# A change to a kernel

A Trainium2 kernel in raw Bass. Each change is traced through the code before it is run; then its result is given, and at the end why.

## The inputs

From the reference program:

~~~python
D_MODEL = 1024
BATCH = 1
SEQ = 512
DEPTH = 2
CHUNK = 64
N_META = 16
META_PAD = CHUNK - N_META
N_A_LAYERS = DEPTH // 2
N_B_LAYERS = DEPTH - N_A_LAYERS
ROPE_THETA = 10000.0
NORM_EPS = 1e-6
NEG_INF = -1e30
RET_HEADS = 4
RET_QK_DIM = D_MODEL // RET_HEADS
RET_V_DIM = 2 * RET_QK_DIM
RET_QK_WIDTH = RET_HEADS * RET_QK_DIM
RET_VAL_WIDTH = RET_HEADS * RET_V_DIM
RET_IN_WIDTH = 2 * RET_QK_WIDTH + 2 * RET_VAL_WIDTH
SWA_HEAD_DIM = 64
SWA_Q_HEADS = D_MODEL // SWA_HEAD_DIM
SWA_KV_HEADS = 4
SWA_GROUP = SWA_Q_HEADS // SWA_KV_HEADS
SWA_WINDOW = 128
WINDOW_CHUNKS = SWA_WINDOW // CHUNK
KV_WIDTH = SWA_KV_HEADS * SWA_HEAD_DIM
N_GROUPS = 4
EXPERTS_PER_GROUP = 4
N_EXPERTS = N_GROUPS * EXPERTS_PER_GROUP
EXPERT_FF = 256
TOP_K_INNER = 2
kernel_name = "yoco_retention_swa_sink_hier_moe"
_drawn_inputs = setup_inputs
def setup_inputs(seed: int = 0) -> dict:
    key = jax.random.key(seed)
    ks = jax.random.split(key, 24)
    f32 = jnp.float32
    def nrm(k, shape, fan_in):
        return jax.random.normal(k, shape, f32) * (fan_in ** -0.5)
    def gain(k, shape):
        return 1.0 + 0.02 * jax.random.normal(k, shape, f32)
    return {
        "x": jax.random.normal(ks[0], (BATCH, SEQ, D_MODEL), f32),
        "meta_tokens": jax.random.normal(ks[1], (N_META, D_MODEL), f32),
        "ret_norm": gain(ks[2], (N_A_LAYERS, D_MODEL)),
        "ret_w_in": nrm(ks[3], (N_A_LAYERS, D_MODEL, RET_IN_WIDTH), D_MODEL),
        "ret_w_out": nrm(ks[4], (N_A_LAYERS, RET_VAL_WIDTH, D_MODEL), RET_VAL_WIDTH),
        "kv_norm": gain(ks[5], (D_MODEL,)),
        "kv_w": nrm(ks[6], (D_MODEL, 2 * KV_WIDTH), D_MODEL),
        "kv_b": 0.02 * jax.random.normal(ks[7], (2 * KV_WIDTH,), f32),
        "swa_norm": gain(ks[8], (N_B_LAYERS, D_MODEL)),
        "swa_w_q": nrm(ks[9], (N_B_LAYERS, D_MODEL, SWA_Q_HEADS * SWA_HEAD_DIM), D_MODEL),
        "swa_b_q": 0.02 * jax.random.normal(ks[10], (N_B_LAYERS, SWA_Q_HEADS * SWA_HEAD_DIM), f32),
        "swa_sinks": 0.5 * jax.random.normal(ks[11], (N_B_LAYERS, SWA_Q_HEADS), f32),
        "swa_w_o": nrm(ks[12], (N_B_LAYERS, SWA_Q_HEADS * SWA_HEAD_DIM, D_MODEL), SWA_Q_HEADS * SWA_HEAD_DIM),
        "swa_b_o": 0.02 * jax.random.normal(ks[13], (N_B_LAYERS, D_MODEL), f32),
        "moe_norm": gain(ks[14], (DEPTH, D_MODEL)),
        "moe_w_group": nrm(ks[15], (DEPTH, D_MODEL, N_GROUPS), D_MODEL),
        "moe_w_router": nrm(ks[16], (DEPTH, D_MODEL, N_EXPERTS), D_MODEL),
        "moe_w_gate": nrm(ks[17], (DEPTH, N_EXPERTS, D_MODEL, EXPERT_FF), D_MODEL),
        "moe_w_up": nrm(ks[18], (DEPTH, N_EXPERTS, D_MODEL, EXPERT_FF), D_MODEL),
        "moe_w_down": nrm(ks[19], (DEPTH, N_EXPERTS, EXPERT_FF, D_MODEL), EXPERT_FF),
        "final_norm": gain(ks[20], (D_MODEL,)),
    }
def setup_inputs(seed=0):
    import zlib
    import numpy as np
    out = dict(_drawn_inputs(seed))
    spreads = {}
    factors = {'kv_norm': 6.954,
     'swa_norm': 7.414,
     'swa_b_q': 5.684,
     'swa_sinks': 8.0,
     'final_norm': 8.7,
     'kv_b': 3.83,
     'swa_b_o': 8.0}
    for name, (base, spread) in spreads.items():
        noise = np.random.default_rng([zlib.crc32(name.encode()), seed]).standard_normal(out[name].shape)
        drawn = base * np.exp(spread * noise) if base else spread * noise
        out[name] = __import__('jax').numpy.asarray(drawn.astype(out[name].dtype))
    for name, factor in factors.items():
        out[name] = (out[name] * factor).astype(out[name].dtype)
    return out
~~~

## The kernel

This version passes the check below. Parts that the changes do not touch are left out, as marked.

~~~python
import numpy as np
from contextlib import ExitStack
import concourse.bass as bass
from concourse import mybir
D = 1024
KT = D // 128
SEQ, N_META, CHUNK = 512, 16, 64
POS = N_META + SEQ
NT = SEQ // 128
META = NT
HALF = POS // 2
HEADS, QK, VD = 4, 256, 512
# ... lines 13 to 36 left out
def pass_of(kind, j):
    return next(p for p, units in enumerate(PASSES) if (kind, j) in units)
# ... lines 39 to 42 left out
def row_groups(k):
    groups, at = [], 0
    for kind in ("single", "pair"):
        units = [j for name, j in PASSES[k] if name == kind]
        if units:
            w, first = width(kind), units[0] * width(kind) + (SINGLES if kind == "single" else 0)
            groups.append((slice(at, at + w * len(units)), slice(first, first + w * len(units))))
            at += w * len(units)
    return groups
# ... lines 52 to 69 left out
def tables():
# ... lines 71 to 82 left out
    c[N_META:, C_VALID + META] = 0.0
# ... lines 84 to 99 left out
    for t in range(5):
        pos = np.arange(128, dtype=f) + (0 if t == META else N_META + 128 * t)
# ... lines 102 to 116 left out
        self.full, self.free = full, free
# ... lines 118 to 128 left out
    def bank(self, name):
        return self.at[name][0]
    def wait_free(self, eng, name, i=0):
# ... lines 132 to 134 left out
    def wait_full(self, eng, name, i=0):
        b, n, per = self.at[name]
        eng.wait_ge(self.full[b], i * per + (n + 1))
    def wait_read(self, eng, name, i=0):
# ... lines 139 to 142 left out
        self.eng, self.sem, self.n, self.i, self.per, self.off = eng, sem, 0, None, 0, 0
# ... lines 144 to 161 left out
def build(nc, a, out):
    F, I, R = mybir.dt.float32, mybir.dt.int32, mybir.dt.float32r
# ... lines 164 to 166 left out
    with ctx:
# ... lines 168 to 171 left out
        def col0(t):
            return 0 if t == META else N_META + 128 * t
        def rows(t):
            return N_META if t == META else 128
# ... lines 176 to 178 left out
        G_RET, G_KV, G_SWA, G_MOE = 0, 1, 2, (3, 4)
# ... lines 180 to 185 left out
        ps = ctx.enter_context(nc.psum_tensor("ps", [128, 8, 512], F))
# ... lines 187 to 193 left out
        ring_r, xT_r = (sb(n + "_r", shape, R) for n, shape in shared[:2])
# ... lines 195 to 248 left out
        w_hi = [pieces(ring_r[:, 2]), pieces(w_hi_b[:, :])]
        cv = Carve()
        gu_arena = cv(2, KT * 512)
        down_arena = cv(5, 2, D)
        yo = cv(2, D)
        logit_f = arena[:, cv.at:cv.at + POS]
        th, hid1, hid = cv(2, FF), cv(FF), cv(2, FF)
        hidT = cv(2, 128)
        next_junk = arena[:, cv.at - 1536:cv.at - 1536 + D]
        cv.at = 22048
        first_junk = arena[:, cv.at:cv.at + D]
        SMALL = 1884
        small = cv(SMALL)
        lg = small[:, SMALL - 100:SMALL].rearrange("p (t e) -> p t e", t=5)
        moe_junk = [first_junk, yo[:, 0, :]]
        x_words = xT[:, :, :].rearrange("p k c -> p (k c)")
        xg = x_words[:, 0:2 * D].rearrange("p (n c) -> p n c", n=2)
        one_hot = xg[:, 1, 0:640].rearrange("p (t s) -> p t s", t=5)
        xgT = x_words[:, 2 * D:4 * D].rearrange("p (n k c) -> p n k c", n=2, k=KT)
        cv.at = 5 * D + KT * POS
        gat_at = {0: 14336, 1: 16384, 2: 27392, 3: 10240}
        gat = [(x_words[:, 0:2 * D] if t == META else arena[:, gat_at[t]:gat_at[t] + 2 * D]).rearrange("p (n c) -> p n c", n=2)
               for t in range(5)]
        late_w = short[:, 0:POS]
        cv.at = 23932
        xn = cv(5, D)
        gu_rows = arena[:, 23932:23932 + KT * 512]
        cv = Carve()
        xn1 = cv(5, D)
        xTk = cv(KT, POS)
        kX = cv(KV_HEADS, NT, 256)
        PT = arena[:, cv.at:cv.at + 4 * 512].rearrange("p (n q) -> p n q", n=4)
        kr, kA, kB = cv(2, 4, 128), cv(4, 64), cv(4, 64)
        kvs = cv(2, 512)
        V, VX = cv(5, 256), cv(NT, 256)
        qs, qA, qr = cv(D), cv(D), cv(D)
        qT1, oT1 = cv(KT, 128), cv(KT, 128)
        stab = cv(NST)
        sink_b, mx, nmx, es, sx, sm, rc = (cv(16) for _ in range(7))
        kvb, qb, bo = cv(512), cv(D), cv(D)
        P = arena[:, 0:16 * 256].rearrange("p (h k) -> p h k", h=16)
        wo_b = arena[:, 5 * D:5 * D + KT * 512].rearrange("p (k n) -> p k n", k=KT)
        cv = Carve()
        fo = cv(NT, D)
        fin_g = cv(D)
        slot_rows = nc.dram_tensor("slot_rows", (SLOTS, D), F).ap()
        slot_out = nc.dram_tensor("slot_out", (LATE, D), F).ap()
        full = [sem(f"bank_full{b}") for b in range(8)]
        free = [sem(f"bank_free{b}") for b in range(8)]
        fl = Fills(full, free)
        kv_in, o_in, q_in = sem("w_kv_in"), sem("w_o_in"), [sem(f"w_q_in{c}") for c in range(2)]
        x_in = [sem(f"x_in_{t}") for t in range(5)]
        piece_in = [[sem(f"w_piece_in{n}_{m}") for m in range(4)] for n in range(2)]
        hi_made, lo_made, x_hi_made, x_lo_made, y_hi_made, y_split = (sem(n) for n in (
            "w_hi_made", "w_lo_made", "x_hi_made", "x_lo_made", "y_hi_made", "y_split"))
        short_made = sem("short_tile_made")
        o_summed, sq_summed = sem("outputs_summed"), sem("squares_summed")
# ... lines 306 to 312 stand in the diff
        norm_plan("n0_", TILES5)
        def head_plan(z, rounds):
            names = ("Q1", "Q2", "K1", "K2", "MU", "V01", "V23", "V4", "S0", "S12", "S34", "VAR",
                     "G0", "G1", "G2", "G3", "O0", "O1", "O2", "O3")
            fl.phase([(x + z, (A, B, C, E)[n % 4]) for n, x in enumerate(names)
                      if z != "a" or x not in ("MU", "VAR")], rounds)
        head_plan("a", 1)
        head_plan("r", HEADS - 2)
        head_plan("s", 1)
        fl.phase([("MUt", A), ("VARt", A), ("W0_01", B), ("W0_23", C), ("W0_4", E),
                  ("W1_01", A), ("W1_23", B), ("W1_4", C)])
        t_blocks, t_blocks_end = {}, {}
        def moe_plan(l):
            fl.phase([(f"m{l}_{t}", 2 * (n % 2)) for n, t in enumerate(MOE_TILES[l])])
            fl.phase([(f"LT{l}_{t}", 4 + n % 2) for n, t in enumerate(MOE_TILES[l])])
            fl.phase([(f"LG{l}", 6), (f"RK{l}", 2), (f"X0_{l}", 0)])
            t_blocks[l] = list(fl.total)
            for b in (0, 5, 6, 7):
                fl.total[b] += ROUNDS
            for b in (2, 3):
                fl.total[b] += ROUNDS // 2
            fl.phase([(f"OT{l}_{t}", 4) for t in MOE_TILES[l]])
            t_blocks_end[l] = list(fl.total)
            fl.phase([(f"LC{l}_{t}", (0, 2, 4, 6, 0)[n]) for n, t in enumerate(TILES5[l:])])
        moe_plan(0)
        fl.phase([(f"n1_{t}", (2, 2, 0, 2, 0)[n]) for n, t in enumerate(TILES5)])
        fl.phase([(f"KV{t}", (4, 5, 6, 7, 4)[n]) for n, t in enumerate(TILES5)])
        fl.phase([("Qa0", 0), ("Qb0", 1)])
        fl.phase([(f"KT{t}", (2, 3, 5, 6, 7)[n]) for n, t in enumerate(TILES5)])
        t_kv = list(fl.total)
        plan = [("QT0", 0)]
        for t in range(NT):
            plan += [(f"S{t}_{p}", p % 6) for p in range(8)]
            if t == NT - 1:
                plan += [(f"WO{t - 1}", 6)]
            if t + 1 < NT:
                plan += [(f"Qa{t + 1}", 6), (f"Qb{t + 1}", 7)]
            plan += [(f"AV{t}_0", 6), (f"AV{t}_1", 7)] + [(f"PT{t}_{n}", n % 4) for n in range(8)]
            if t + 1 < NT:
                plan += [(f"QT{t + 1}", 0)]
            if t != NT - 2:
                plan += [(f"WO{t}", 4)]
        fl.phase(plan)
        t_swa = list(fl.total)
        moe_plan(1)
        def all_read(eng, totals):
            for b in range(8):
                if totals[b]:
                    eng.wait_ge(free[b], totals[b])
        def pair(b):
            return ps[:, b:b + 2, 0:HALF]
        def halves(ap):
            return ap.rearrange("p (g c) -> p g c", g=2)
        def sigs(names, tag):
            return {n: sem(f"{n}{tag}") for n in names.split()}
        nrm = {k: sigs("sq_done var_done rstd_done xn_done", k) for k in ("_r", "_m0", "_s", "_m1", "_f")}
        q_ready, k_ready, gt_done, squared, y_ready, wo_used = (sem(n) for n in (
            "q_ready", "k_ready", "gate_tanh_done", "squared", "y_ready", "w_out_used"))
        mo = [sigs("eg_in eg_out d_in d_out mask_ready eb_ready slot_ready scattered "
                   "tanh_done y_out0 y_out1 x_in0 x_in1 "
                   "gathered0 gathered1 gathered2 gathered3 gathered4 gath_used gather_ready late_ready", f"_{l}") for l in range(2)]
        gu_in, down_in = ([sem(f"{n}{s}") for s in range(W_SLOTS)] for n in ("gate_up_in", "down_in"))
        gu_again, down_again = sem("gate_up_again_in"), sem("down_again_in")
        s_swat, kr_ready, V_ready, VX_zero, VX_ready = (sem(n) for n in (
            "swa_tables_in", "k_rotated", "V_ready", "VX_zeroed", "VX_ready"))
        kv_x_ready = sem("kv_features_ready")
        q_rot, m_ready, p_exp, snk_exp, p_scaled, first_parts_used, k_padded, bo_added = (sem(n) for n in (
            "q_rotated", "max_ready", "p_exp", "sink_exp", "p_scaled", "first_parts_used", "k_padded", "bo_added"))
        wo_b_in = sem("w_o_b_in")
        fin_done, s_out, fin_in = sem("final_done"), sem("out_stored"), sem("final_gain_in")
        dsem = {k: sem(f"dve_steps_{k}") for k in ("retention", "attention")}
        dsem_m = [sem(f"dve_steps_moe{l}") for l in range(2)]
        def gu(k):
            return {0: ring[:, 0], 1: gu_arena[:, 0], 2: gu_arena[:, 1], 3: gu_rows, 4: ring[:, 1], 5: ring[:, 2]}[k % W_SLOTS]
        def down(k):
            s = k % W_SLOTS
            return down_rows if s == ROWS_SLOT else down_arena[:, s - (s > ROWS_SLOT)]
        def by_row(w):
            return w.rearrange("p (k c) -> p k c", k=KT)
        W_KV, W_Q, W_O = 1, (2, 0), 1
        w_kv, w_q, w_o = by_row(ring[:, W_KV]), [by_row(ring[:, c]) for c in W_Q], by_row(ring[:, W_O])
        def gens(j):
            return len(range(j % W_SLOTS, EXPERTS, W_SLOTS))
        def guess_arrived(eng, arrived, l, j):
            eng.wait_ge(arrived[j % W_SLOTS], 16 * (l * (gens(j) + 1) + 1))
        def pair_arrived(eng, arrived, l, j):
            guess = j % W_SLOTS in GUESSED
            eng.wait_ge(arrived[j % W_SLOTS], 16 * (l * (gens(j) + guess) + guess + j // W_SLOTS + 1))
        def pairs_through(k):
            return sum(PAIRS_IN_PASS[:k + 1])
        def singles_arrived(eng, arrived, l, k):
            eng.wait_ge(arrived, 16 * (l * EXPERTS + pairs_through(k)))
        QK_, V_C, G_ = 0, 1, 2
        def head_of(z, i):
            return {"a": 0, "r": i + 1, "s": HEADS - 1}[z]
        def piece_number(z, i, c, m):
            return i * 12 + (12 + 4 * c + m + 1) if z == "r" else 12 * head_of(z, i) + 4 * c + m + 1
        def out_piece_number(n, m):
            return 12 * HEADS + 4 * n + m + 1
        def piece_arrived(eng, z, i, c, m):
            if c == V_C:
                eng.wait_ge(piece_in[1][m], i * 16 + 32 if z == "r" else 16 * head_of(z, i) + 16)
            else:
                late = 16 if c == G_ else 0
                eng.wait_ge(piece_in[0][m], i * 32 + (48 + late) if z == "r" else 32 * head_of(z, i) + 16 + late)
        def out_piece_arrived(eng, n, m):
# ... lines 419 to 425 stand in the diff
            return ap.rearrange("p a b -> p (a b)")
        def view(at, *shape):
            v = small[:, at:at + int(np.prod(shape))]
            if len(shape) == 1:
                return v
            names = "abc"[:len(shape)]
            return v.rearrange(f"p ({' '.join(names)}) -> p {' '.join(names)}", **dict(zip(names[1:], shape[1:])))
        sizes = dict(MASK=96, T1=5, TOP=5, EQ=20, OHG=20, EG=20, SEL=20, M1=5, M2=5, OH1=20, OH2=20, DX=5,
                     MA=80, MB=80, W1=5, W2=5, PRE=96, N_=16, D_=16, Z16=16, ID=16, PP=17, S_=16, OWN=16, SPAN=32, LEFT=16,
                     IL=16, CL2=32, CL=16, THR=18, WT=18, CA=16, CC=16, G64=16, HB=16, POSN=80, PC=80, DBL=80, SLOT=10,
                     LOOK=10, PLACE=10, PL=10, WE=10, GF=10, EO=16, XO=16, FREE=16, DIF=16, ET=64, CMP=512)
        ends = np.cumsum([0] + list(sizes.values())).tolist()
        (_, T1, TOP, EQ, OHG, EG, SEL, M1, M2, OH1, OH2, DX, MA, MB, W1, W2, PRE, N_, D_, Z16, ID, PP, S_, OWN, SPAN, LEFT,
         IL, CL2, CL, THR, WT, CA, CC, G64, HB, POSN, PC, DBL, SLOT, LOOK, PLACE, PL, WE, GF, EO, XO, FREE, DIF, ET, CMP) = ends[:-1]
        G44 = POSN
        late_hot = [view(CMP + 128 * n, 128) for n in range(2)]
        late_second = view(CMP + 256, 128)
        assert ends[-1] <= SMALL - 100, ends[-1]
        block = ctx.enter_context(nc.Block())
        B_ROWS, B_HID, B_YA, B_YB = 0, 5, 6, 7
        def gu_bank(k):
            return 2 + k % 2
        def round_count(l, b, k):
            return t_blocks[l][b] + (k // 2 if b in (2, 3) else k) + 1
        def round_full(eng, l, b, k):
            eng.wait_ge(full[b], round_count(l, b, k))
        def round_read(eng, l, b, k):
            eng.wait_ge(free[b], round_count(l, b, k))
        def rows_loaded(k):
            return groups_until(k, 1)
        def results_stored(k):
            return groups_until(k, 0)
        def tiles_of(k):
            at = 0
            for kind, j in PASSES[k]:
                for _ in range(width(kind) // BLK):
                    yield slice(at, at + BLK), j
                    at += BLK
        def weights_arrived(eng, pairs_in, singles_in, l, k):
            for kind, j in PASSES[k]:
                if kind == "pair":
                    pair_arrived(eng, pairs_in, l, j)
                else:
                    singles_arrived(eng, singles_in, l, pass_of("pair", j))
        def outputs_read(eng, n):
            for m in range(4):
                b, at, _ = fl.at[f"O{m}a"]
                per = fl.at[f"O{m}r"][2]
                eng.wait_ge(free[b], n * per + (at + 1))
        def head_pair(p):
            return (4 * (p // 2) + p % 2, 4 * (p // 2) + p % 2 + 2)
        def part_buffer_free(eng, t, n):
            earlier = (t, 0) if n >= 4 else (t - 1, 1)
            if earlier[0] < 0:
                return
            if n % 4 < 2:
                eng.wait_ge(first_parts_used, 2 * earlier[0] + earlier[1] + 1)
# ... lines 483 to 497 left out
        def _(sp):
# ... lines 499 to 505 left out
            def head(z, i):
                w = a["w_ret"][1:HEADS]
                for m, last in enumerate(("Q1", "Q2", "K1", "K2")):
# ... lines 509 to 606 left out
        def _(pe):
            mm = nc.tensor.matmul
            def transposed(tag, tiles, src, sig, only=None):
                for n, t in enumerate(tiles):
# ... lines 611 to 620 left out
            transposed("n0_", TILES5, ret_xn, nrm["_r"])
            def split_product(dst, a_parts, b_parts, start, stop):
                terms = ((0, 0), (0, 1), (1, 0))
                for n, (x, y) in enumerate(terms):
                    last = mm(dst, a_parts[x], b_parts[y], start=(start and n == 0), stop=(stop and n == 2))
                return last
            def short_product(dst, both, b_parts, start, stop):
                for n, part in enumerate(b_parts):
# ... lines 629 to 641 left out
            def first_queries():
                for m, name in enumerate(("Q1a", "Q2a")):
# ... lines 644 to 648 left out
                for m, name in enumerate(("Q1a", "Q2a")):
# ... lines 650 to 658 left out
            def head(z, i):
                if z == "a":
                    first_queries()
                for m, name in enumerate(("Q1", "Q2", "K1", "K2")):
# ... lines 663 to 670 left out
                for name, tiles in (("V01", (0, 1)), ("V23", (2, 3)), ("V4", (4,))):
                    b = fl.bank(name + z)
                    fl.wait_free(pe, name + z, i)
                    for g, t in enumerate(tiles):
                        c = slice(128 * t, 128 * t + 128)
                        if t == 0:
                            for k in range(KT):
                                for n, x in enumerate((x_hi, x_lo)):
# ... lines 679 to 682 left out
                        for k in range(KT):
                            weights = w_hi[0][:, :, k, :], w_lo[1][:, :, k, :]
                            if t == 0:
                                last = mm(columns(b, 128), x_hi[:, k, c], weights[1], start=False, stop=(k == KT - 1))
                            elif t == NT:
                                last = short_product(columns(b + g, 2 * SHORT), x_short[:, k, :], weights,
                                                     k == 0, k == KT - 1)
                            else:
                                last = split_product(columns(b + g, 128), (x_hi[:, k, c], x_lo[:, k, c]), weights,
                                                     k == 0, k == KT - 1)
                    last.then_inc(full[b], 1)
                hd = head_of(z, i)
                pe.wait_ge(q_ready, hd * 2 + 2)
                pe.wait_ge(k_ready, hd * 2 + 2)
                b = fl.bank("S0" + z)
                fl.wait_free(pe, "S0" + z, i)
                for g in range(2):
                    for k in range(2):
                        last = mm(ps[:, b + g, 0:HALF], kT[:, k, 0:128],
                                  qT[:, k, HALF * g:HALF * g + HALF], start=(k == 0), stop=(k == 1))
                last.then_inc(full[b], 1)
                for name, tiles in (("S12", (1, 2)), ("S34", (3, 4))):
                    b = fl.bank(name + z)
                    fl.wait_free(pe, name + z, i)
                    for g, t in enumerate(tiles):
                        for at in ((0, SHORT) if t == NT else (0,)):
                            for k in range(2):
                                last = mm(ps[at:at + (SHORT if t == NT else 128), b + g, 0:POS - 128 * t],
                                          kT[:, k, POS - SHORT:POS] if t == NT else kT[:, k, 128 * t:128 * t + 128],
                                          qT[:, k, 128 * t:POS], start=(k == 0), stop=(k == 1))
                    last.then_inc(full[b], 1)
                if z != "a":
                    pe.wait_ge(sq_summed, hd)
                    head_mean("VAR" + z, sq_sum, i)
                for m in range(4):
                    pe.wait_ge(lo_made, piece_number(z, i, G_, m))
                    feature_major_product(f"G{m}{z}", i, m)
                for name in ("S0", "S12", "S34"):
                    fl.wait_read(pe, name + z, i)
                for m in range(4):
                    b = fl.bank(f"O{m}{z}")
                    fl.wait_free(pe, f"O{m}{z}", i)
                    for g in range(2):
                        lo, hi = HALF * g, HALF * g + HALF
                        tiles = [t for t in range(NT + 1) if 128 * t < hi]
                        for t in tiles:
                            c, r = max(128 * t, lo), key_rows(t)
                            last = mm(ps[:, b + g, c - lo:HALF], v_tm[0:r, t, 128 * m:128 * m + 128],
                                      scores_of(t)[0:r, c - 128 * t:hi - 128 * t],
                                      start=(t == 0), stop=(t == tiles[-1]))
                    last.then_inc(full[b], 1)
            head("a", 0)
            with pe.Fori(0, HEADS - 2) as i:
                head("r", i)
            head("s", 0)
            for hf in range(2):
# ... lines 739 to 744 stand in the diff
                        b = fl.bank(name)
                        if c == 0:
                            fl.wait_free(pe, name)
                        for g, t in enumerate(tiles):
                            at = slice(col0(t), col0(t) + rows(t))
                            for k in range(KT):
                                weights = w_hi[n % 2][:, :, k, :], w_lo[1 - n % 2][:, :, k, :]
                                ends = c == 0 and k == 0, c == 1 and k == KT - 1
                                if t == META:
                                    last = short_product(columns(b + g, SHORT + N_META), y_short[:, KT * c + k, :], weights, *ends)
                                else:
                                    last = split_product(columns(b + g, rows(t)),
                                                         (y_hi[c][:, k, at], y_lo[:, KT * c + k, at]), weights, *ends)
                            if n == 0 and t == 0:
                                pe.wait_ge(o_summed, HEADS)
                                head_mean("MUt", last_pairs[:, 0, :], 0)
                        if c == 1:
                            last.then_inc(full[b], 1)
                        elif name == "W0_01":
                            pe.wait_ge(sq_summed, HEADS)
                            head_mean("VARt", sq_sum, 0)
                    if c == 0:
                        last.then_inc(wo_used, 1)
            def experts(l):
                m, tiles = mo[l], MOE_TILES[l]
                def logits(t):
                    c, b, r = col0(t), fl.bank(f"LT{l}_{t}"), rows(t)
                    fl.wait_read(pe, f"m{l}_{t}")
                    fl.wait_free(pe, f"LT{l}_{t}")
                    for k in range(KT):
                        last = mm(ps[0:20, b, 0:r], wr[:, l, k, :], xT[:, k, c:c + r], start=(k == 0), stop=(k == KT - 1))
                    last.then_inc(full[b], 1)
                def logits_to_tokens(t):
                    fl.wait_read(pe, f"LT{l}_{t}")
                    return nc.tensor.transpose(ps[0:rows(t), 6, 20 * t:20 * t + 20], logit_f[0:20, col0(t):col0(t) + rows(t)],
                                               ident[0:20, 0:20])
                for n in range(len(tiles) + 1):
                    if n < len(tiles):
                        transposed(f"m{l}_", tiles, xn, nrm[f"_m{l}"], tiles[n])
                    if n:
                        logits(tiles[n - 1])
                fl.wait_free(pe, f"LG{l}")
                for t in tiles:
                    last = logits_to_tokens(t)
                last.then_inc(full[6], 1)
                n = EXPERTS * (5 - l)
                pe.wait_ge(m["mask_ready"], 1)
                nt = len(tiles)
                mm(ps[:, 2, 0:n + 16], tri, masks(l)[:, 0:n + 16], start=True, stop=False)
                for t in range(nt):
                    last = mm(ps[:, 2, 16 * (t + 1):n + 16].rearrange("p (t e) -> p t e", e=16), ones,
                              masks(l)[:, 16 * t:16 * t + 16].unsqueeze(1).to_broadcast([128, nt - t, 16]),
                              start=False, stop=(t == nt - 1))
                last.then_inc(full[2], 1)
                for t in tiles[-2:]:
                    fl.wait_read(pe, f"LT{l}_{t}")
# ... lines 801 to 803 left out
                for c in range(2):
                    for i, t in enumerate(tiles):
                        last = mm(ps[:, c, :], one_hot[0:rows(t), t, :], xn[0:rows(t), t, 512 * c:512 * c + 512],
                                  start=(i == 0), stop=(i == len(tiles) - 1))
# ... lines 808 to 834 left out
                def down_project(k):
                    weights_arrived(pe, down_in, down_again, l, k)
                    round_read(pe, l, B_HID, k)
                    for n, b in enumerate((B_YA, B_YB)):
# ... lines 839 to 845 left out
                def late_weights(n):
                    t = tiles[n]
# ... lines 848 to 854 left out
                for k in range(1, ROUNDS):
# ... lines 856 to 860 left out
                    if k - 3 in range(len(tiles)):
# ... lines 862 to 874 left out
            def key_values(n, t):
# ... lines 876 to 879 left out
                for k in range(KT):
                    if k == KT // 2 and n + 1 < len(TILES5):
                        transposed("n1_", TILES5, xn1, nrm["_s"], TILES5[n + 1])
# ... lines 883 to 887 left out
            transposed("n1_", TILES5, xn1, nrm["_s"], TILES5[0])
            for n, t in enumerate(TILES5):
# ... lines 890 to 924 left out
            def project_out(t):
# ... lines 926 to 931 left out
                for c, w in enumerate((w_o, wo_b)):
# ... lines 933 to 938 left out
            for t in range(NT):
# ... lines 940 to 955 left out
                def transpose_part(n):
# ... lines 957 to 960 left out
                    for hh in range(4):
                        last = nc.tensor.transpose(ps[:, b, 128 * hh:128 * hh + 128],
                                                   P[:, 4 * j + hh, 128 * c:128 * c + 128], ident)
# ... lines 964 to 994 left out
        def _(act):
            def squares(tiles, sig, junk, ready, only=None):
                for n, t in enumerate(tiles):
# ... lines 998 to 1005 left out
            act.dma_start(h[0:N_META, META, :], a["meta_tokens"]).then_inc(x_in[META], 16)
# ... lines 1007 to 1010 left out
            squares(TILES5, nrm["_r"], ret_junk, lambda t: act.wait_ge(x_in[t], 16))
            def hi_part(slot, to, m):
                nc.scalar.activation(w_hi[to][:, m], w_raw[slot][:, m], ACT.Copy).then_inc(hi_made, 1)
            for n, t in enumerate(TILES5):
# ... lines 1015 to 1027 left out
            def head(z, i):
# ... lines 1029 to 1037 left out
                for m, last in enumerate(("Q1", "Q2", "K1", "K2")):
# ... lines 1039 to 1091 left out
            def experts(l, ready):
                m = mo[l]
                squares(MOE_TILES[l], nrm[f"_m{l}"], moe_junk[l], ready)
                for t in MOE_TILES[l]:
# ... lines 1096 to 1142 left out
                for k in range(1, ROUNDS):
# ... lines 1144 to 1147 left out
                    if k - 3 in range(len(MOE_TILES[l])):
                        late_weights(MOE_TILES[l][k - 3])
                hidden_of(ROUNDS - 1)
                results_of(ROUNDS - 1)
            def after_retention(t):
                for hf in range(2):
                    fl.wait_read(act, f"W{hf}_4" if t == META else f"W{hf}_{'01' if t < 2 else '23'}")
            experts(0, after_retention)
            def query_features(n, t):
                b, c = fl.bank(f"n1_{t}"), slice(col0(t), col0(t) + rows(t))
                act.wait_ge(kv_x_ready, n + 1)
                if t == META:
# ... lines 1160 to 1165 left out
            for n, t in enumerate(TILES5):
                squares(TILES5, nrm["_s"], next_junk, lambda t: act.wait_ge(mo[0]["gath_used"], TILES5.index(t) + 1), t)
# ... lines 1168 to 1171 left out
            for n, t in enumerate(TILES5):
# ... lines 1173 to 1175 left out
                if t == META:
                    act.wait_ge(k_padded, 1)
                    for tt in range(NT):
                        last = nc.scalar.activation(kX[:, :, tt, 0:N_META], src[:, :, 0:r], ACT.Copy)
# ... lines 1180 to 1209 left out
            squares(MOE_TILES[1], nrm["_f"], next_junk, lambda t: act.wait_ge(mo[1]["gath_used"], t + 1))
        @block.vector
        def _(dve):
# ... lines 1213 to 1217 left out
            def norm_tile(sig, n, t, dst):
                r = rows(t)
                dve.wait_ge(sig["rstd_done"], n + 1)
                V_.tensor_scalar(dst[0:r, t, :], h[0:r, t, :], rstd[0:r, t:t + 1], None, ALU.mult)\
                    .then_inc(sig["xn_done"], 1)
# ... lines 1223 to 1226 left out
            def feature_major(tag, t, gain):
                b = fl.bank(f"{tag}{t}")
                fl.wait_full(dve, f"{tag}{t}")
                gained(xT, b, 0, gain, col0(t), rows(t))
                gained(xT, b, 1, gain, col0(t), rows(t)).then_inc(free[b], 1)
            V_.memset(zero, 0.0).then_inc(s_zero, 1)
            for n, t in enumerate(TILES5):
                norm_tile(nrm["_r"], n, t, ret_xn)
                if n == 1:
                    dve.wait_ge(s_gains, 32)
                if n:
                    feature_major("n0_", TILES5[n - 1], G_RET)
                if n >= 2:
                    low_x(n - 2, TILES5[n - 2])
            feature_major("n0_", TILES5[-1], G_RET)
# ... lines 1242 to 1281 left out
            def head(z, i):
                hd = head_of(z, i)
                if z != "a":
                    sum_outputs(i if z == "r" else HEADS - 2, o_pairs)
                for lo, hi, dst, sig in (("Q1", "Q2", qT, q_ready), ("K1", "K2", kT, k_ready)):
                    bl, bh = fl.bank(lo + z), fl.bank(hi + z)
                    fl.wait_full(dve, lo + z, i)
                    V_.tensor_tensor(halves(tmp[0]), pair(bl), halves(rope_c), ALU.mult)
                    fl.wait_full(dve, hi + z, i)
                    step.done(V_.tensor_tensor(halves(tmp[1]), pair(bh), halves(rope_s), ALU.mult))
                    V_.tensor_tensor(halves(tmp[2]), pair(bh), halves(rope_c), ALU.mult).then_inc(free[bh], 1)
                    V_.tensor_tensor(halves(tmp[3]), pair(bl), halves(rope_s), ALU.mult).then_inc(free[bl], 1)
                    step.wait()
                    V_.tensor_tensor(dst[:, 0, :], tmp[0], tmp[1], ALU.subtract).then_inc(sig, 1)
                    fl.wait_read(dve, hi + z, i)
                    fl.wait_read(dve, lo + z, i)
                    V_.tensor_tensor(dst[:, 1, :], tmp[2], tmp[3], ALU.add).then_inc(sig, 1)
                    dve.wait_ge(sig, hd * 2 + 2)
                if z != "a":
                    center(z, i)
                    sum_squares(z, i)
                dec = decay[:, bass.ds(hd, 1), :].rearrange("p a c -> p (a c)") if z == "r" else decay[:, hd, :]
                short = con[:, C_DECAY:C_DECAY + HEADS * N_META].rearrange("p (a c) -> p a c", a=HEADS)
                dec_short = short[:, bass.ds(hd, 1), :].rearrange("p a c -> p (a c)") if z == "r" else short[:, hd, :]
                b = fl.bank("S0" + z)
                fl.wait_full(dve, "S0" + z, i)
                V_.tensor_tensor(halves(s_first), pair(b), halves(dec), ALU.mult).then_inc(free[b], 1)
                for name, tiles in (("S12", (1, 2)), ("S34", (3, 4))):
                    b = fl.bank(name + z)
                    fl.wait_full(dve, name + z, i)
                    for g, t in enumerate(tiles):
                        n, r = POS - 128 * t, key_rows(t)
                        last = V_.tensor_tensor(scores_of(t)[0:r], ps[0:r, b + g, 0:n],
                                                dec_short[0:r] if t == NT else dec[0:r, 0:n], ALU.mult)
                    last.then_inc(free[b], 1)
                if z != "a":
                    gated(z, i)
                if z == "s":
                    for name in ("S0", "S12", "S34"):
                        fl.wait_read(dve, name + z)
                    split_y(HEADS // 2, 0)
                for m in range(4):
                    b = fl.bank(f"G{m}{z}")
                    dve.wait_ge(gt_done, hd * 4 + (m + 1))
                    V_.scalar_tensor_tensor(halves(gate[:, m, :]), halves(gate[:, m, :]), 1.0, pair(b),
                                            ALU.add, ALU.mult).then_inc(free[b], 1)
            head("a", 0)
            with dve.Fori(0, HEADS - 2) as i:
                step.rounds(i, 6)
                head("r", i)
            step.end(HEADS - 2)
            head("s", 0)
            fl.wait_full(dve, "G3s")
            for hd in range(HEADS // 2):
                split_y(hd, hd + 1)
            sum_outputs(HEADS - 1, last_pairs)
            center("t", 0)
            sum_squares("t", 0)
# ... lines 1340 to 1368 stand in the diff
                    V_.tensor_copy(lg[0:N_META, META, :], ps[0:N_META, 6, 20 * META:20 * META + 20])
                V_.tensor_copy(flat(lg[:, 0:NT, :]), ps[:, 6, 0:20 * NT]).then_inc(free[6], 1)
                fl.wait_read(dve, f"LG{l}")
                g, e = lg[:, 0:nt, 0:GROUPS], lg[:, 0:nt, GROUPS:20]
                ge = e.rearrange("p t (g e) -> p t g e", g=GROUPS)
                step.done(V_.memset(masks(l)[:, 16 * nt:16 * nt + 16], 0.0))
                rev = con[:, C_REV:C_REV + 4].unsqueeze(1).to_broadcast([128, nt, 4])
                def v(at, *shape):
                    return view(at, *shape)
                def over4(x):
                    return x.unsqueeze(2).to_broadcast([128, nt, 4])
                def first_max(src, top, eq, one):
                    step(V_.tensor_reduce(top, src, X, ALU.max))
                    step(V_.tensor_tensor(eq, src, over4(top), ALU.is_ge))
                    step(V_.tensor_tensor(eq, eq, rev, ALU.mult))
                    step(V_.tensor_reduce(v(T1, nt), eq, X, ALU.max))
                    step(V_.tensor_tensor(one, eq, over4(v(T1, nt)), ALU.is_equal))
                first_max(g, v(TOP, nt), v(EQ, nt, 4), v(OHG, nt, 4))
                V_.tensor_tensor(v(EG, nt, 4), g, over4(v(TOP, nt)), ALU.subtract).then_inc(m["eg_in"], 1)
                g4 = v(G44, nt, 4, 4)
                step(V_.tensor_tensor(g4, ge, v(OHG, nt, 4).unsqueeze(3).to_broadcast([128, nt, 4, 4]), ALU.mult))
                step(V_.tensor_reduce(v(SEL, nt, 4), g4.rearrange("p t g e -> p t e g"), X, ALU.add))
                first_max(v(SEL, nt, 4), v(M1, nt), v(EQ, nt, 4), v(OH1, nt, 4))
                step(V_.scalar_tensor_tensor(v(SEL, nt, 4), v(OH1, nt, 4), -1e30, v(SEL, nt, 4), ALU.mult, ALU.add))
                first_max(v(SEL, nt, 4), v(M2, nt), v(EQ, nt, 4), v(OH2, nt, 4))
                V_.tensor_tensor(v(DX, nt), v(M2, nt), v(M1, nt), ALU.subtract).then_inc(m["d_in"], 1)
                if l == 0:
                    step(V_.tensor_tensor(v(OHG, nt, 4), v(OHG, nt, 4), over4(con[:, C_VALID:C_VALID + nt]), ALU.mult))
                for at, oh in ((MA, OH1), (MB, OH2)):
                    step.done(V_.tensor_tensor(v(at, nt, 4, 4), v(OHG, nt, 4).unsqueeze(3).to_broadcast([128, nt, 4, 4]),
                                               v(oh, nt, 4).unsqueeze(2).to_broadcast([128, nt, 4, 4]), ALU.mult))
                step.wait()
                V_.tensor_tensor(masks(l)[:, 0:16 * nt], v(MA, 16 * nt), v(MB, 16 * nt), ALU.add)\
                    .then_inc(m["mask_ready"], 1)
                dve.wait_ge(m["eg_out"], 1)
                step(V_.tensor_reduce(v(T1, nt), v(EG, nt, 4), X, ALU.add))
                step(V_.reciprocal(v(TOP, nt), v(T1, nt)))
                dve.wait_ge(m["d_out"], 1)
                step(V_.tensor_scalar(v(T1, nt), v(DX, nt), 1.0, None, ALU.add))
                step(V_.reciprocal(v(T1, nt), v(T1, nt)))
                step(V_.tensor_tensor(v(W1, nt), v(TOP, nt), v(T1, nt), ALU.mult))
                step(V_.tensor_tensor(v(W2, nt), v(W1, nt), v(DX, nt), ALU.mult))
                fl.wait_full(dve, f"RK{l}")
                count = ps[:, 2, 16 * nt:16 * nt + 16]
                def c16(x, n):
                    return x.unsqueeze(2).to_broadcast([128, 16, n])
                def each16(x):
                    return x.unsqueeze(1).to_broadcast([128, 16, 16])
                num = con[:, C_NUM:C_NUM + 16]
                passed = v(CMP, 16, THRESH)
                step(V_.tensor_tensor(passed, c16(count, THRESH),
                                      con[:, C_THR:C_THR + THRESH].unsqueeze(1).to_broadcast([128, 16, THRESH]), ALU.is_gt))
                pos = v(POSN, nt, 16)
                V_.tensor_copy(pos, ps[:, 2, 0:16 * nt].rearrange("p (t e) -> p t e", e=16)).then_inc(free[2], 1)
                step.done(V_.tensor_reduce(v(N_, 16), passed, X, ALU.add))
                step.done(V_.memset(v(Z16, 16), 0.0))
                step(V_.tensor_reduce(v(D_, 16), passed[:, :, 1:THRESH:2], X, ALU.add))
# ... lines 1426 to 1474 left out
                for n, at in enumerate((MA, MB)):
# ... lines 1476 to 1519 left out
                def late_weights(n):
                    t = tiles[n]
                    r, hot = rows(t), late_hot[n % 2]
                    if n >= 2:
                        fl.wait_full(dve, f"OT{l}_{tiles[n - 2]}")
                    for c, dst in enumerate((hot, late_second)):
# ... lines 1526 to 1529 left out
                def widen(k):
                    round_full(dve, l, B_ROWS, k)
                    for g in range(2):
                        last = gained(xgT[:, k % 2], 0, g, G_MOE[l], 0, 128)
# ... lines 1534 to 1587 left out
            norm_tile(nrm["_s"], 0, a, xn1)
# ... lines 1589 to 1593 left out
            norm_tile(nrm["_s"], 1, b_, xn1)
# ... lines 1595 to 1598 left out
            norm_tile(nrm["_s"], 2, c_, xn1)
# ... lines 1600 to 1603 left out
            norm_tile(nrm["_s"], 3, d, xn1)
            kv_features(d)
            norm_tile(nrm["_s"], 4, e, xn1)
# ... lines 1607 to 1624 left out
            for n, t in enumerate(TILES5):
# ... lines 1626 to 1659 left out
            for c, name in enumerate(("Qa0", "Qb0")):
# ... lines 1661 to 1666 left out
            for t in range(NT):
# ... lines 1668 to 1708 left out
                if t == NT - 1:
                    for n in range(t):
                        norm_tile(nrm["_m1"], n, n, xn)
# ... lines 1712 to 1715 left out
            def final_norm(t):
                dve.wait_ge(nrm["_f"]["rstd_done"], t + 1)
# ... lines 1718 to 1730 left out
        def _(pool):
            G = nc.gpsimd
            def deviations(tiles, sig, only=None):
                for n, t in enumerate(tiles):
# ... lines 1735 to 1744 left out
            deviations(TILES5, nrm["_r"])
# ... lines 1746 to 1759 left out
            def experts(l):
                m, tiles = mo[l], MOE_TILES[l]
                deviations(tiles, nrm[f"_m{l}"])
# ... lines 1763 to 1765 left out
                for t in tiles:
                    r = rows(t)
                    for c in range(2):
                        G.indirect_dma_start(slot_rows, bass.IndirectOffsetOnAxis(slot_i[0:r, c, t:t + 1], 0),
                                             xn[0:r, t, :], None).then_inc(m["scattered"], 16)
# ... lines 1771 to 1790 left out
                for t in TILES5[l:]:
                    r = rows(t)
                    if t == NT - 1:
                        round_full(pool, l, B_YB, ROUNDS - 1)
                        if l == 0:
                            deviations(TILES5, nrm["_s"], (0,))
# ... lines 1797 to 1801 left out
            deviations(TILES5, nrm["_s"], (1, 2, 3, 4))
            pool.wait_ge(s_swat, 80)
            for t in range(NT):
                pool.wait_ge(nrm["_s"]["xn_done"], t + 2)
# ... lines 1806 to 1808 left out
            for n, t in enumerate(TILES5):
# ... lines 1810 to 1814 left out
            for t in range(NT):
                G.tensor_copy(VX[0:N_META, t, :], V[0:N_META, META, :]).then_inc(VX_ready, 1)
# ... lines 1817 to 1819 left out
            deviations(MOE_TILES[1], nrm["_f"])
# ... lines 1821 to 1827 left out
def _layout(i):
# ... lines 1829 to 1837 left out
    out["w_ret_out"] = np.stack([_pieces(w[D * c:D * c + D, 512 * hf:512 * hf + 512])
                                 for hf in range(2) for c in range(2)])
# ... lines 1840 to 1862 left out
~~~

## The check

Each version is built for the chip and then run in the instruction-level simulator with its race detector on. The run must end, and the outputs must be finite and agree with the reference within bounds. A version can fail by a data race, a semaphore race, a deadlock, NaN or inf, wrong values, a read of memory that it has not written, or a refusal by the build. The simulator fills memory that was never written with NaN and refuses most reads of bytes that still belong to an earlier tile. The race detector takes semaphore waits and drains, with what follows from them, as order. Queue order serves between TensorE's matmuls and transposes, except in the row-tile case below; on another engine it does not order a compute instruction's write after an earlier compute instruction's read, whatever the distance. It also counts as data races, when nothing orders them, two engines on one PSUM bank and 32-partition quadrant, reads included; two matmuls from different row tiles of one tiling mode into one bank and quadrant; and two Pool instructions in which different Q7 cores both read or both write the same 16 partitions, the cores being counted from each operand's start partition. A wait on an engine's compute instruction covers its earlier compute instructions. Most reads of SBUF or PSUM bytes last written under another tensor's name are refused, padding included.

## Change 1, to the kernel above

~~~diff
--- before.py
+++ after.py
@@ -306,7 +306,7 @@
         s_const, s_zero, s_zeroed, s_rt, s_gains = (sem(n) for n in (
             "const_in", "zero_made", "slots_zeroed", "ret_tables_in", "gains_in"))
         TILES5 = [META, 0, 1, 2, 3]
-        MOE_TILES = [[0, 1, 2, 3, META], [0, 1, 2, 3]]
+        MOE_TILES = [[0, 1, META, 2, 3], [0, 1, 2, 3]]
         A, B, C, E = 0, 2, 4, 6
         def norm_plan(tag, tiles, pairs=4):
             fl.phase([(f"{tag}{t}", 2 * (n % pairs)) for n, t in enumerate(tiles)])
@@ -419,7 +419,7 @@
             eng.wait_ge(piece_in[1 - n % 2][m], 16 * ((HEADS if n % 2 == 0 else 2 * HEADS) + n // 2 + 1))
         def out_chunk_used(eng, n):
             if n % 2:
-                fl.wait_full(eng, f"W{n // 2}_4")
+                fl.wait_full(eng, "W0_4" if n == 1 else "W1_23")
             else:
                 eng.wait_ge(wo_used, n // 2 + 1)
         def flat(ap):
@@ -739,6 +739,8 @@
                 groups = [(f"W{hf}_01", (0, 1)), (f"W{hf}_23", (2, 3)), (f"W{hf}_4", (META,))]
                 for c in range(2):
                     n = 2 * hf + c
+                    if n == 3:
+                        groups = [groups[0], groups[2], groups[1]]
                     pe.wait_ge(y_split, HEADS if hf or c else HEADS - 1)
                     pe.wait_ge(lo_made, out_piece_number(n, 3))
                     for name, tiles in groups:
@@ -1340,29 +1342,35 @@
             dve.wait_ge(s_zeroed, 32 * HEADS)
             gated("t", 0)
             split_y(HEADS - 1, HEADS - 1)
-            for hf in range(2):
-                for name, t, n in ((f"W{hf}_01", 0, 2), (f"W{hf}_23", 2, 2)):
-                    b = fl.bank(name)
-                    fl.wait_full(dve, name)
-                    hh = h[:, t:t + n, 512 * hf:512 * hf + 512]
-                    V_.tensor_tensor(hh, ps[:, b:b + 2, :], hh, ALU.add).then_inc(free[b], 1)
-                    if hf == 1:
-                        for tt in (t, t + 1):
-                            norm_tile(nrm["_m0"], tt, tt, xn)
+            def add_rows(hf, name, t):
+                b = fl.bank(name)
+                fl.wait_full(dve, name)
+                hh = h[:, t:t + 2, 512 * hf:512 * hf + 512]
+                V_.tensor_tensor(hh, ps[:, b:b + 2, :], hh, ALU.add).then_inc(free[b], 1)
+            def add_meta(hf):
                 b = fl.bank(f"W{hf}_4")
                 fl.wait_full(dve, f"W{hf}_4")
                 hh = h[0:N_META, META, 512 * hf:512 * hf + 512]
                 step(V_.tensor_tensor(hh, ps[0:N_META, b, :], hh, ALU.add))
                 V_.tensor_tensor(hh, ps[SHORT:SHORT + N_META, b, :], hh, ALU.add).then_inc(free[b], 1)
+            add_rows(0, "W0_01", 0)
+            add_rows(0, "W0_23", 2)
+            add_meta(0)
+            add_rows(1, "W1_01", 0)
+            for n in range(2):
+                norm_tile(nrm["_m0"], n, MOE_TILES[0][n], xn)
+            add_meta(1)
+            norm_tile(nrm["_m0"], 2, META, xn)
+            add_rows(1, "W1_23", 2)
             def experts(l):
                 m, tiles, nt = mo[l], MOE_TILES[l], 5 - l
                 step = Steps(dve, dsem_m[l])
                 if l == 0:
                     step.done(V_.memset(lg[:, META, :], 0.0))
-                feature_major(f"m{l}_", tiles[0], G_MOE[l])
-                norm_tile(nrm[f"_m{l}"], nt - 1, tiles[-1], xn)
-                for t in tiles[1:]:
+                for n, t in enumerate(tiles):
                     feature_major(f"m{l}_", t, G_MOE[l])
+                    if n < (1 if l else 2):
+                        norm_tile(nrm[f"_m{l}"], 3 + n, tiles[3 + n], xn)
                 fl.wait_full(dve, f"LG{l}")
                 if l == 0:
                     step.wait()
~~~

### Trace

1. The hunks in order.
 - `MOE_TILES[0]` becomes `[0, 1, META, 2, 3]` (META = 4). This touches the bank plan `m0_*`, `LT0_*`, `OT0_*` and every loop over `tiles` for layer 0.
 - `out_chunk_used` for odd n waits on `W0_4` (n = 1) or `W1_23` (n = 3).
 - The TensorE loop for n = 3 visits `W1_01`, `W1_4`, `W1_23`.
 - The Vector tail is split into `add_rows` and `add_meta`, and now runs `W1_01`, norms 0 and 1, `add_meta(1)`, norm META, `W1_23`.
 - `experts` on Vector norms the remaining tiles between feature copies.

2. Bank plan of the output product. With A, B, C, E = 0, 2, 4, 6, the fills are `W0_01` bank 2, `W0_23` 4, `W0_4` 6, `W1_01` 0, `W1_23` 2, `W1_4` 4. Does swapping `W1_4` and `W1_23` change any per-bank order? Bank 2 still sees `W0_01` then `W1_23`, and bank 4 sees `W0_23` then `W1_4`. The Fills counts are kept per bank, so `full[4]` and `full[2]` keep their values. Both `wait_free` calls lie at c = 0 (n = 2), where the order is unchanged.

3. Accumulation at n = 3. `ends` gives start only at c = 0, k = 0 and stop at c = 1, k = 7. The three groups use banks 0-1, 4 and 2-3, so no zero region is shared. `groups` is rebound only on the very last trip. `last.then_inc(wo_used, 1)` is under `c == 0`, which keeps the old order. `last.then_inc(full[b], 1)` uses the reordered name and its own b.

4. `out_chunk_used`. For n = 1 the last group is still `W0_4`; `n // 2` was 0, so this is the same wait. For n = 3 the last group is now `W1_23`, and the Trainium skill (TensorE page) states that matmuls start and complete in program order, so `full[2]` from `W1_23` covers all reads of chunk 3. The old name would have released it too early; the new one does not.

5. PSUM sharing between Vector and TensorE during n = 3. Vector reads banks 0-1 (`W1_01`) while TensorE fills 4, then 2-3. `add_meta(1)` reads bank 4 after `full[4]` while TensorE writes 2-3. Banks stay distinct, so no collision arises.

6. Could the new Vector order deadlock? Norm 0 waits `rstd_done` 1, which needs ScalarE's square of tile 0, gated by `after_retention(0)`: reads of `W0_01` and `W1_01`. Both precede it. Norm 1 has the same gates. Norm META has n = 2 and waits `rstd_done` 3; its square waits for reads of `W0_4` and `W1_4`, done in `add_meta(0)` and `add_meta(1)`. `W1_4` fills before `W1_23` on TensorE, so no wait runs backwards. Might `squares` (body left out) issue the square of index 3 before finishing rstd of index 2? Index 3 is tile 2, which waits for `W1_23`, added after norm META, so such a pipeline would hang. The old program had the same shape: norm 1 stood before the add of `W1_23`, while the square of index 2 (tile 2) waited on it. A one-ahead pipeline in ScalarE or Pool would have hung there, and that version ran to the end. The look-ahead is therefore absent.

7. Vector `experts(0)`, by trip. n = 0: feature `m0_0`, then norm 3 on `tiles[3]` = 2. n = 1: feature `m0_1`, then norm 4 on `tiles[4]` = 3. n = 2, 3, 4: features META, 2, 3. Indices 0, 1, 2 were normed earlier, so `xn_done` reaches 5 in list order. Layer 1: only n = 0 norms index 3, tile 3, exactly the old `nt - 1, tiles[-1]`.

8. TensorE against that. Banks are `m0_0` 0, `m0_1` 2, `m0_4` 0, `m0_2` 2, `m0_3` 0. `m0_0` needs `W1_01` read; `m0_1` needs `W1_23` read; both adds precede the first feature copy. TensorE issues transpose 0, transpose 1, logits 0, transpose META, logits 1. `LT0_0` in bank 4 needs `W1_4` freed by `add_meta(1)`: done. Transpose META needs the third norm, already issued, and bank 0 free after feature `m0_0`. Transpose 2 needs norm 3, which follows feature `m0_0` only. No cycle appears. `LT0_1` in bank 5 follows the Vector read of `W0_23` through the wait on `m0_1` reads.

9. Logits. Banks `LT0` go 4, 5, 4, 5, 4 for tiles 0, 1, META, 2, 3, and the ScalarE loop uses the same list. `logits_to_tokens(t)` addresses column `20 * t`, so order does not alter placement. `for t in tiles[-2:]` becomes 2 and 3, the last fills of banks 5 and 4, again the right pair. The transposes overwrite and do not accumulate, so META clearing bits in the first quadrant earlier does no harm.

10. Ranks, gathers and late weights. The rank matmuls use `for t in range(nt)` over `masks(l)[:, 16 * t...]`, indexed by tile number, so slot order is unchanged. The one-hot product starts at i = 0 and stops at the last list entry; a 16-row contraction in the middle adds to all 128 output rows. `late_weights(n)` takes `tiles[n]` on TensorE and Vector, and ScalarE takes `MOE_TILES[l][k - 3]`: the same list. `OT0` fills stay in bank 4 in list order. `late_hot[n % 2]` for META was n = 4, buffer 0, and is n = 2, buffer 0. The `LC` and gather loops use `TILES5`, which is unchanged.

11. Vector dependencies. `add_meta` keeps `step(...)` between the two adds to `h`; it is called before any later part of the Vector stream, and two step calls are made in all, as before. Norm META reads `h` only after `rstd_done` 3, which follows the square, which follows the free increment of the second add. `add_rows` takes `t:t + 2`, the old extent.

12. Newly early write: `xn[0:16, META]`, arena words 28028 to 29052, while TensorE may still run `W1_23`. Does `W1_23` read those words? It reads `y_hi[1]`, `y_lo`, `w_hi[1]`, `w_lo[0]`. Their placement is in left-out lines. The old program wrote `xn` tiles 0 and 1 during `W1_23` and `W1_4`, and tiles 2 and 3 during `W1_4`; that clears words 23932 to 28028 of the weight parts, but says nothing of the last 1024 words. No printed line makes them overlap, so this stays an open risk.

13. Conversely, norms 2 and 3 now fall later; they and the feature copies into `xT` follow `full[2]` of `W1_23`, the last matmul group of the product. That is at least as safe as the old order.

14. Other waits on `W1_4` as "product finished". The printed ones are `after_retention` and the Vector add, and both want that tile only. Left-out Sync and Pool lines could hold another; none is shown.

15. Weighing. Per-bank counts, the tile list and the norm indices agree across engines, and the end-of-chunk wait was moved with the order. The riskiest new access is the early `xn` META write beside `W1_23`; its wait on `rstd_done` orders it after `W1_4` alone, and the placement of the operands is not printed. If it overlaps, the result is a data race. The printed lines show no fault, so a pass is forecast.

Verdict before the run: it passes the check (chance of passing: 72 in 100).

### Result

The version passed the check. It also gave the right result on a Trainium2 chip.

## Why change 1 passed

A near version failed with a data race:

~~~text
RaceCondition: Single-core race (core 0)
WRITE(ring) without proper synchronization with prior op READ(ring_r) which is PE instruction #2626, but this WRITE is only synchronized with PE instructions through #2624. The current op is SDMA packets on HWDGE queue of SP (qSPDynamicHW) engines 0,1,2,3,4,5,6,7,8,9,10,11,12,13,14,15 (#70 on engine 0).
Prior Instruction I-3933 :  PE Matmult out=[dt.float32@ps_set+1024:[[4096, 128], [1, 512]]] in=[dt.float32r@ring_r_set:[[12288, 128], [1024, 4], [1, 128]], dt.float32r@y_hi_b_set+272:[[4224, 128], [1, 128]]] start_tensor_calc=False stop_tensor_calc=False tile_size=(128, 128) tile_position=(0, 0) 
[cut]
~~~

From that version to this one:

~~~diff
--- before.py
+++ after.py
@@ -420,5 +420,5 @@
         def out_chunk_used(eng, n):
             if n % 2:
-                fl.wait_full(eng, f"W{n // 2}_4")
+                fl.wait_full(eng, "W0_4" if n == 1 else "W1_23")
             else:
                 eng.wait_ge(wo_used, n // 2 + 1)
~~~

The easiest place to break was the release of the last output-weight chunk. For n = 3 the hunk `groups = [groups[0], groups[2], groups[1]]` makes `W1_23` the final group, so a wait on `W1_4` no longer means the chunk is fully read. The line `fl.wait_full(eng, "W0_4" if n == 1 else "W1_23")` follows the new order. The Trainium skill states that TensorE matmuls complete in program order, so that increment covers every earlier read.

The near version kept `f"W{n // 2}_4"`, which is `W1_4` for n = 3. Its message shows an SP DMA WRITE(ring) against a PE READ(ring_r). The matmul's output offset, 1024, is bank 2 at 512 words a bank, and its `y_hi_b_set+272` is `col0(2)`: tile 2 of `W1_23`. The write was ordered through PE instruction #2624 only, and the read is #2626. Likely #2624 ends `W1_4`, and #2626 is the second of the three terms of `split_product`, the y_hi by w_lo one.

In the kernel before the change `W1_4` came last, so the old wait sufficed. The deciding rule, that a buffer's release must follow its last reader, comes from the code and the message.

The trace in hindsight. The forecast was right, and step 4 decided it: it names the new last group, cites TensorE completion order and says the old name would release too early, which the near version's run confirms. The bank list of step 2 agrees with offset 1024 being `W1_23`, and the words 28028 to 29052 of step 12 recount correctly.

Step 12 left open whether the early `xn` META write overlaps operands of `W1_23`, since their placement is not printed; the pass settles that no race is reported. Step 14's doubt about unseen waits closes in the same way. Step 6 inferred the body of `squares` from the old program's run instead of from printed lines.

To carry over. When matmul groups that share a weight buffer are reordered, find the wait that releases the buffer for the next DMA and check that it names the group now issued last.
